# A change to a kernel

A Trainium2 kernel in raw Bass. Each change is traced through the code before it is run; then its result is given, and at the end why.

## The inputs

From the reference program:

~~~python
D_MODEL = 2048
BATCH = 1
SEQ = 512
DEPTH = 1
HEAD_DIM = 128
HEADS_PER_GROUP = 4
ATTN_GROUPS = ((128, 1), (512, 4), (2048, 16))
N_ATTN_HEADS = HEADS_PER_GROUP * len(ATTN_GROUPS)
ATTN_OUT_WIDTH = HEADS_PER_GROUP * HEAD_DIM
HQ = N_ATTN_HEADS * HEAD_DIM
SSM_WIDTH = D_MODEL // 2
SSM_GROUP = 16
SSM_GROUPS = SSM_WIDTH // SSM_GROUP
SSM_STATE = 64
D_FF = -(-8 * D_MODEL // (3 * 256)) * 256
IN_SIZES = (HQ, HQ, HQ, SSM_WIDTH, D_MODEL, D_MODEL)
IN_WIDTH = sum(IN_SIZES)
IN_SPLITS = tuple(int(i) for i in np.cumsum(IN_SIZES)[:-1])
EPS = 1e-6
DT_MIN = 1e-3
DT_MAX = 1e-1
kernel_name = 'hybrid_dilated_attn_s5_gated'
_drawn_inputs = setup_inputs
def setup_inputs(seed: int = 0) -> dict:
    key = jax.random.key(seed)
    ks = jax.random.split(key, 24)
    def nrm(k, shape, scale):
        return jax.random.normal(k, shape, jnp.float32) * scale
    def gain(k, n):
        return 1.0 + 0.02 * jax.random.normal(k, (DEPTH, n), jnp.float32)
    g, p, c = SSM_GROUPS, SSM_STATE, SSM_GROUP
    return {
        'x': nrm(ks[0], (BATCH, SEQ, D_MODEL), 1.0),
        'norm_mix_pre': gain(ks[1], D_MODEL),
        'w_in': nrm(ks[2], (DEPTH, D_MODEL, IN_WIDTH), D_MODEL ** -0.5),
        'w_attn_up': nrm(ks[3], (DEPTH, ATTN_OUT_WIDTH, D_MODEL), ATTN_OUT_WIDTH ** -0.5),
        'ssm_a_re': -0.5 + 0.01 * jax.random.normal(ks[4], (DEPTH, g, p), jnp.float32),
        'ssm_a_im': jnp.pi * jnp.arange(p, dtype=jnp.float32)[None, None, :] + 0.01 * jax.random.normal(ks[5], (DEPTH, g, p), jnp.float32),
        'ssm_log_dt': jax.random.uniform(ks[6], (DEPTH, g), jnp.float32, math.log(DT_MIN), math.log(DT_MAX)),
        'ssm_b_re': nrm(ks[7], (DEPTH, g, p, c), (2 * c) ** -0.5),
        'ssm_b_im': nrm(ks[8], (DEPTH, g, p, c), (2 * c) ** -0.5),
        'ssm_c_re': nrm(ks[9], (DEPTH, g, c, p), (2 * p) ** -0.5 * 4.0),
        'ssm_c_im': nrm(ks[10], (DEPTH, g, c, p), (2 * p) ** -0.5 * 4.0),
        'ssm_d': nrm(ks[11], (DEPTH, SSM_WIDTH), 1.0),
        'w_glu_v': nrm(ks[12], (DEPTH, SSM_WIDTH, D_MODEL), SSM_WIDTH ** -0.5),
        'w_glu_g': nrm(ks[13], (DEPTH, SSM_WIDTH, D_MODEL), SSM_WIDTH ** -0.5),
        'w_out': nrm(ks[14], (DEPTH, D_MODEL, D_MODEL), D_MODEL ** -0.5),
        'norm_mix_post': gain(ks[15], D_MODEL),
        'norm_ffn_pre': gain(ks[16], D_MODEL),
        'w_ffn_gate': nrm(ks[17], (DEPTH, D_MODEL, D_FF), D_MODEL ** -0.5),
        'w_ffn_up': nrm(ks[18], (DEPTH, D_MODEL, D_FF), D_MODEL ** -0.5),
        'w_ffn_down': nrm(ks[19], (DEPTH, D_FF, D_MODEL), D_FF ** -0.5),
        'norm_ffn_post': gain(ks[20], D_MODEL),
    }
def setup_inputs(seed=0):
    import zlib
    import numpy as np
    out = dict(_drawn_inputs(seed))
    spreads = {}
    factors = {'ssm_a_re': 8.0, 'norm_mix_post': 3.352, 'norm_ffn_pre': 3.499, 'norm_ffn_post': 4.975}
    for name, (base, spread) in spreads.items():
        noise = np.random.default_rng([zlib.crc32(name.encode()), seed]).standard_normal(out[name].shape)
        drawn = base * np.exp(spread * noise) if base else spread * noise
        out[name] = __import__('jax').numpy.asarray(drawn.astype(out[name].dtype))
    for name, factor in factors.items():
        out[name] = (out[name] * factor).astype(out[name].dtype)
    return out
~~~

## The kernel

This version passes the check below. Parts that the changes do not touch are left out, as marked.

~~~python
from contextlib import ExitStack
import math
import concourse.bass as bass
from concourse import mybir
F32 = mybir.dt.float32
F32R = mybir.dt.float32r
ALU = mybir.AluOpType
ACT = mybir.ActivationFunctionType
AX = mybir.AxisListType.X
P = 128
SEQ = 512
D = 2048
CLS = SEQ // P
KT = D // P
# ... lines 15 to 24 left out
NST = 64
# ... lines 26 to 28 left out
OG = HG // OCT
KPAD = (2 * L - 1) * CH
FF = 5632
FFG = FF // SEQ
# ... lines 33 to 42 left out
B_QKV = (16, 16 + N_QKV)
# ... lines 44 to 49 left out
MIX_UNITS = 2 * 7
UNITS = MIX_UNITS + 4 * (FFG - 1)
DN_USED = MIX_UNITS // 2 + 2 * (FFG - 1)
PROD0 = 4
LO0 = 8
DKT = FF // P
START = 2
# ... lines 57 to 63 left out
def build(nc, A, out):
    ctx = ExitStack()
    with ctx:
        def sem(name):
            return ctx.enter_context(nc.semaphore(name))
        base = 16512
# ... lines 70 to 75 stand in the diff
        w_lo = at_kb("w_lo", 88, [P, 2, 1024], F32R)
        ident = at_kb("ident", 96, [P, P])
        pen = at_kb("pen", 96.5, [P, P])
# ... lines 79 to 124 left out
        y_hi = at_kb("y_hi", 161, [P, SSM // P, SEQ], F32R)
        y_lo = at_kb("y_lo", 191.75, [P, SSM // P, SEQ], F32R)
        y_act = at_kb("y_act", 185, [P, 2, SEQ])
# ... lines 128 to 130 left out
        sq_t = at_kb("sq_t", 204, [P, SEQ])
        r_hi = [at_kb(f"r_hi{i}", 100 + 8 * i, [P, 1024], F32R) for i in range(4)]
        r_lo = [at_kb(f"r_lo{i}", 104 + 8 * i, [P, 1024], F32R) for i in range(4)]
        raw_b = at_kb("raw_b", 100, [P, 4, 1024])
        w_hi_b = at_kb("w_hi_b", 116, [P, 2, 1024], F32R)
        w_lo_b = at_kb("w_lo_b", 124, [P, 2, 1024], F32R)
# ... lines 137 to 142 stand in the diff
        p1_s = at_kb("p1_s", 204, [P, 2 * P])
        u2_s = at_kb("u2_s", 205, [P, 2 * P])
        q_s = at_kb("q_s", 206, [P, 2 * P])
        f_raw = at_kb("f_raw", 196, [P, 4, SEQ])
        f_hi = [at_kb(f"f_hi{i}", kb, [P, SEQ], F32R) for i, kb in enumerate((180, 188))]
        f_lo = [at_kb(f"f_lo{i}", kb, [P, SEQ], F32R) for i, kb in enumerate((182, 190))]
        e_hi = at_kb("e_hi", 132, [P, 4, 1024], F32R)
        e_lo = at_kb("e_lo", 148, [P, 4, 1024], F32R)
        ef_hi = at_kb("ef_hi", 164, [P, 4, SEQ], F32R)
        ef_lo = at_kb("ef_lo", 172, [P, 4, SEQ], F32R)
        o_gain = at_kb("o_gain", 0, [P, CLS, D])
        x2_b = at_kb("x2_b", 32, [P, CLS, D])
        o_sq = at_kb("o_sq", 100, [P, 4, SEQ])
# ... lines 156 to 161 stand in the diff
        mix_lo_b = at_kb("mix_lo_b", 169, [P, 2, 1024], F32R)
        mix_t_sum = at_kb("mix_t_sum", 177, [P, KT // 2, P])
        sg = [at_kb(f"sg{i}", kb, [P, 2, SEQ]) for i, kb in enumerate((181, 185))]
        mix_p1 = at_kb("mix_p1", 189, [P, 2 * P])
        mix_u2 = at_kb("mix_u2", 190, [P, 2 * P])
        mix_q = at_kb("mix_q", 140, [P, 2 * P])
        au_c = at_kb("au_c", 132, [P, 2, SEQ])
        gl_c = at_kb("gl_c", 136, [P, 2, SEQ])
        def by_kt(t):
            return t.rearrange("p (k n) -> p k n", n=P)
# ... lines 172 to 182 stand in the diff
                return 28 * g + 7 * (self.first + j - 4 * self.g0)
            def slot(self, j, p):
                return (7 * j + p + self.slot0) % 4
            def blocks(self, j):
                r = self.raws[j % 2][:, :, :].rearrange("p s (k f n) -> p (s k) f n", f=2, n=P)
                return {(kh, f): r[:, 8 * kh:8 * kh + 8, f, :] for kh in range(2) for f in range(2)}
# ... lines 189 to 198 stand in the diff
        u_d = nc.dram_tensor("u_d", [L, SSM, NCH], F32, kind="Internal").ap()
        g_d = nc.dram_tensor("g_d", [OCT, P, OG * 2 * P], F32, kind="Internal").ap()
        h_d = nc.dram_tensor("h_d", [OCT, P, OG * 2, (L + 1) * CH], F32, kind="Internal").ap()
        au_d = nc.dram_tensor("au_d", [P, KT, SEQ], F32, kind="Internal").ap()
        gl_d = nc.dram_tensor("gl_d", [P, KT, SEQ], F32, kind="Internal").ap()
        m_d = nc.dram_tensor("m_d", [P, KT, SEQ], F32, kind="Internal").ap()
        x2_d = nc.dram_tensor("x2_d", [P, CLS * D], F32, kind="Internal").ap()
        f_d = nc.dram_tensor("f_d", [DKT, P, SEQ], F32, kind="Internal").ap()
# ... lines 207 to 287 left out
        f_made = sem("f_made")
# ... lines 289 to 294 left out
        gl_stored = sem("gl_stored")
        m_made = sem("m_made")
# ... lines 297 to 313 left out
        product = sem("product")
        p1_copied = sem("p1_copied")
# ... lines 316 to 322 stand in the diff
        f_stored = [sem(f"f_stored{a}") for a in range(2)]
        f_in = [sem(f"f_in{s}") for s in range(4)]
# ... lines 325 to 330 left out
        def load(sp, m, quads, w, row_tiles, rows0, cols0, n):
            if not isinstance(rows0, int):
# ... lines 333 to 340 left out
        def split_hi(act, m, quads):
            act.wait_ge(landed[m % 4], 16 * (m // 4 + 1 + (MIX_UNITS // 2 if m >= B_WO else 0)) + 16 * quads)
# ... lines 343 to 348 left out
            if m == B_WO:
                act.wait_ge(product, PROD0 + 7 * MIX_UNITS - 1)
            if m == B_WO + 1:
                act.wait_ge(product, PROD0 + 7 * MIX_UNITS)
            nc.scalar.activation(w_hi[:, m % 2, :], raw[:, m % 4, :], ACT.Copy).then_inc(hi_ready, 1)
# ... lines 354 to 357 left out
        def piece_f(pe, m, quads, banks, x_hi, x_lo, kt0, first, last, halfway=None, halves=False):
            pe.wait_ge(lo_ready, m + 1 + 4 * quads)
            wh = w_hi[:, m % 2, :].rearrange("p (k n) -> p k n", n=256)
            wl = w_lo[:, m % 2, :].rearrange("p (k n) -> p k n", n=256)
            for k in range(4):
                for f in range(2):
                    cols = slice(f * P, f * P + P)
                    o = ps[:, 2 * banks + f, :]
                    nc.tensor.matmul(o, wh[:, k, cols], x_hi[:, kt0 + k, :], start=first and k == 0, stop=False,
                                     skip_group_check=halves)
                    nc.tensor.matmul(o, wh[:, k, cols], x_lo[:, kt0 + k, :], start=False, stop=False,
                                     skip_group_check=halves)
# ... lines 370 to 374 left out
        def piece_f_half(pe, m, h, wh, wl, kt0, first):
            pe.wait_ge(lo_ready, m + 1)
            wh = wh.rearrange("p (k n) -> p k n", n=256)
            wl = wl.rearrange("p (k n) -> p k n", n=256)
            toks = slice(2 * P * h, 2 * P * h + 2 * P)
            for k in range(4):
                for f in range(2):
                    cols = slice(f * P, f * P + P)
                    o = ps[:, f, toks]
                    nc.tensor.matmul(o, wh[:, k, cols], a_hi[:, kt0 + k, toks], start=first and k == 0, stop=False,
                                     skip_group_check=True)
                    nc.tensor.matmul(o, wh[:, k, cols], a_lo[:, kt0 + k, toks], start=False, stop=False,
                                     skip_group_check=True)
                    mm = nc.tensor.matmul(o, wl[:, k, cols], a_hi[:, kt0 + k, toks], start=False, stop=False,
                                          skip_group_check=True)
# ... lines 390 to 407 left out
        def last_mix_pieces(pe):
            for c in range(CLS):
                toks = slice(c * P, c * P + P)
                o = ps[:, c, :]
                for i in range(4):
# ... lines 413 to 415 left out
                    wh, wl = (w.rearrange("p (k n) -> p k n", n=512) for w in kept(m))
# ... lines 417 to 425 left out
        def piece_v(pe, m, quads, banks, kt0, first, last):
            pe.wait_ge(lo_ready, m + 1 + 4 * quads)
            wh = w_hi[:, m % 2, :].rearrange("p (k n) -> p k n", n=256)
            wl = w_lo[:, m % 2, :].rearrange("p (k n) -> p k n", n=256)
            for k in range(4):
                for c in range(CLS):
# ... lines 432 to 435 left out
                    nc.tensor.matmul(o, a_hi[:, kt0 + k, toks], wl[:, k, :], start=False, stop=False,
                                     skip_group_check=True)
# ... lines 438 to 440 left out
        def piece_t(pe, m, quads, bank0, x_hi, x_lo, kt0, first, last, before=None, done=None):
            pe.wait_ge(lo_ready, m + 1 + 4 * quads)
            wh = w_hi[:, m % 2, :].rearrange("p (k n) -> p k n", n=512)
# ... lines 444 to 457 left out
        def load_f(sp, n, groups, kt):
            if n < DKT and n % 2 == 0:
                sp.wait_ge(f_stored[n // 2 % 2], START + 16 * (n // 4) + 16)
            sp.wait_ge(f_lo_ready, F0 + n - 3 + 4 * groups)
            sp.dma_start(f_raw[:, n % 4, :], f_d[bass.ds(kt, 1)].rearrange("k p n -> p (k n)")).then_inc(f_in[n % 4], 16)
        def down_hi(act, n, groups):
            m = B_DN + n
            act.wait_ge(landed[n % 4], 16 * (m // 4 + DN_USED + 1) + 16 * groups)
            if n < 4:
                act.wait_ge(product, PROD0 + 7 * UNITS - 3 + n)
            else:
                act.wait_ge(piece_done, m - 3 + 4 * groups)
            if n == 0:
                act.wait_ge(unit_lo, LO0 + 7 * UNITS - 2)
            if n == 1:
                act.wait_ge(f_stored[0], START + 16 * FFG)
            nc.scalar.activation(FFN.hi[(n + 2) % 4], raw[:, n % 4, :], ACT.Copy).then_inc(hi_ready, 1)
# ... lines 475 to 482 left out
        def load_unit(sp, ph, g, j, w, cols):
            if not isinstance(cols, int):
                cols = sp.snap(cols)
            for i in range(4):
                if i == 0:
# ... lines 488 to 491 left out
                    sp.wait_ge(unit_lo, LO0 - 7 + ph.times7(g, j))
# ... lines 493 to 496 left out
        def unit_landed(eng, ph, g, j, kh):
            for i in (2 * kh, 2 * kh + 1):
                if j % 2:
                    eng.wait_ge(landed_b[i], 32 * g + 16 * (ph.used_b + 1 + j // 2 - 2 * ph.g0))
                else:
                    eng.wait_ge(landed[i], 32 * g + 16 * (ph.used + 1 + j // 2 - 2 * ph.g0))
        def operand(ph, j, i):
            b = ph.blocks(j)
            return (b[0, 0], b[1, 1], b[0, 0], b[0, 1], ph.t_sum[:, :, :], b[1, 0], b[1, 0])[i]
        def operand_hi(act, ph, g, j, i):
            if i in (0, 1):
                unit_landed(act, ph, g, j, i)
            if i in (2, 3, 4, 6):
                act.wait_ge(t_made, 4 * ph.at(g, j) + {4: 1, 3: 2, 2: 3, 6: 4}[i])
            act.wait_ge(product, ph.times7(g, j) + i + 1)
            nc.scalar.activation(by_kt(ph.hi[ph.slot(j, i)]), operand(ph, j, i), ACT.Copy).then_inc(unit_hi, 1)
        def operand_lo(dve, ph, g, j, i):
            slot = ph.slot(j, i)
            dve.wait_ge(unit_hi, ph.times7(g, j) + i + 1)
            nc.vector.tensor_tensor(by_kt(ph.lo[slot]), operand(ph, j, i), by_kt(ph.hi[slot]).bitcast(F32), ALU.subtract
# ... lines 517 to 528 stand in the diff
                if ph is MIX and j < 2:
                    pe.wait_ge(gl_made, 7 + j)
                    pe.wait_ge(gated, START + 9 + j)
            if p == 2:
                pe.wait_ge(q_made, u + START - 1)
            if p == 3:
                pe.wait_ge(c21_made, u + START - 1)
# ... lines 536 to 540 left out
            if p == 4:
                pe.wait_ge(u2_made, u + START + 1)
# ... lines 543 to 556 stand in the diff
        def f_split_hi(act, n, groups, dst):
            act.wait_ge(f_in[n % 4], 16 * (n // 4 + 1) + 16 * groups)
            nc.scalar.activation(dst, f_raw[:, n % 4, :], ACT.Copy).then_inc(f_hi_ready, 1)
        def f_split_lo(dve, n, groups, dst, hi):
            dve.wait_ge(f_hi_ready, n + 1 + 4 * groups)
            nc.vector.tensor_tensor(dst, f_raw[:, n % 4, :], hi.bitcast(F32), ALU.subtract).then_inc(f_lo_ready, 1)
        def end_split_hi(act, i, m):
            act.wait_ge(landed[m % 4], 16 * (m // 4 + DN_USED + 1))
            nc.scalar.activation(e_hi[:, i, :], raw[:, m % 4, :], ACT.Copy).then_inc(hi_ready, 1)
# ... lines 566 to 569 left out
        def piece_d(pe, n, groups, first, last, bank_free=None):
# ... lines 571 to 573 left out
            wh = FFN.hi[(n + 2) % 4].rearrange("p (d n) -> p d n", n=512)
# ... lines 575 to 587 left out
        def end_pieces(pe, n):
            for c in range(CLS):
                toks = slice(c * P, c * P + P)
                for d in range(2):
                    o = ps[:, 2 * c + d, :]
                    for i in range(4):
# ... lines 594 to 596 left out
                        wh = e_hi[:, i, :].rearrange("p (d n) -> p d n", n=512)[:, d, :]
# ... lines 598 to 738 left out
        def pe_qkv(pe, pr, g, between=None, ks=range(12)):
            for k in ks:
                m, quads, kt0, first, last = B_QKV[pr] + k, 3 * g, 4 * (k % 4), k % 4 == 0, k % 4 == 3
# ... lines 742 to 817 left out
        def pe_outputs(pe, b):
# ... lines 819 to 828 left out
            for e in range(OG):
                for gh in range(2):
                    g = group(b, gh, e)
                    nc.tensor.matmul(out(gh, e), u_all[:, g, :], t_q[b // 2][:, g % 16, :], start=e == 0, stop=False,
                                     skip_group_check=True)
# ... lines 834 to 848 left out
        def _(pe):
            pe.wait_ge(const, 1)
            pe.wait_ge(gain_in, 32)
            nc.tensor.transpose(ps[:, 7, 0:2 * KT], gain_rows[:, :], ident[0:2 * KT, 0:2 * KT]).then_inc(gain_tr, 1)
# ... lines 853 to 862 left out
            for it in range(2):
                for k in range(0 if it else 2, 8):
                    if k % 4 == 0:
                        pe.wait_ge(u_copied, START - 1 + 2 * it + k // 4)
                    piece_f(pe, B_U + k, 2 * it, k // 4, a_hi, a_lo, 4 * (k % 4), k % 4 == 0, k % 4 == 3,
                            halves=it == 0 and k < 4)
# ... lines 869 to 908 left out
                    for p in range(7):
                        unit_product(pe, MIX, g, j, p)
# ... lines 911 to 917 stand in the diff
                    pe.wait_ge(mrg_lo, (0, 1, 2, 4, 6, 7).index(k) + 1)
# ... lines 919 to 925 stand in the diff
                piece_t(pe, B_WO + k, 0, 4 * (1 - k // 8 % 2), a_hi, a_lo, 2 * (k % 8), k % 8 == 0, k % 8 == 7)
            last_mix_pieces(pe)
# ... lines 928 to 941 left out
            for k in range(4, 16):
                if k % 8 == 0:
                    pe.wait_ge(silu, START + k // 8)
                if k % 8 == 4:
                    pe.wait_ge(f_made, START + k // 8)
                piece_f(pe, B_FF + k, 0, k // 4 % 2, a_hi, a_lo, 4 * (k % 4), k % 4 == 0, k % 4 == 3)
# ... lines 948 to 951 left out
            def down_bank_free(c, d):
# ... lines 953 to 962 stand in the diff
                for k in range(4):
                    piece_d(pe, DKT * h + k, 0, k == 0, False, None if k else
                            (lambda c, d: pe.wait_ge(out_gained, 2 * c + d + 1)) if h else down_bank_free)
# ... lines 966 to 1007 left out
        def act_tables(act, half, k):
            if k in (3, 5, 7, 9):
# ... lines 1010 to 1013 left out
                nc.scalar.activation(g_st[:, :, :, :].rearrange("p a b n -> p (a b n)"), pair(3),
                                     ACT.Copy).then_inc(g_copied, 1)
                act.wait_ge(g_copied, b + 1)
                act.dma_start(g_d[b], g_st[:, :, :, :].rearrange("p a b n -> p (a b n)")).then_inc(g_stored, 16)
            if k == 10:
                act.wait_ge(k_copied, 4 * half + 4)
# ... lines 1020 to 1024 left out
        def act_qkv(act, pr, g, after=None, ks=range(1, 13)):
# ... lines 1026 to 1062 left out
        def _(act):
# ... lines 1064 to 1100 left out
            for it in range(2):
                for k in range(1, 9):
# ... lines 1103 to 1106 left out
                    if k % 4 == 0:
# ... lines 1108 to 1116 left out
                        for f in range(2):
                            row = 512 * it + 256 * s + P * f
# ... lines 1119 to 1139 left out
            def act_gelu(t):
# ... lines 1141 to 1147 left out
                nc.scalar.activation(y_hi[:, t, :], y_act[:, t % 2, :], ACT.Copy).then_inc(gelu_hi, 1)
            for k in range(1, 9):
# ... lines 1150 to 1153 left out
                nc.scalar.activation(mrg[:, 2 * k - 2:2 * k, :].rearrange("p a n -> p (a n)"), pair((k - 1) % 2),
                                     ACT.Copy).then_inc(au_copied, 1)
                for t in GELU_AT[k - 1]:
                    act_gelu(t)
            def gate_glu(it):
                if it == 1:
                    act.wait_ge(merge_step, START + 3)
                if it >= 2:
                    act.wait_ge(gl_stored, 16 * (it - 1))
                act.wait_ge(piece_done, B_Y0 + 4 * it + 4)
                nc.scalar.activation(sig_g[:, :], pair(2 * ((it + 1) % 2) + 1), ACT.Sigmoid).then_inc(gated, 1)
            def gate_sum_hi(c, i):
# ... lines 1166 to 1175 left out
                nc.scalar.activation(o, t[:, :, :], ACT.Copy).then_inc(gs_hi_ready, 1)
            def mrg_split_hi(i):
                a, b = MRG_RUNS[i]
                if i in (0, 3):
                    act.wait_ge(mrg_in[i // 3], 16)
                    act.wait_ge(product, PROD0 + 7 * MIX_UNITS - (2, 0)[i // 3])
                if i == 5:
                    act.wait_ge(m_made, 7)
                nc.scalar.activation(a_hi[:, a:b, :], mrg[:, a:b, :], ACT.Copy).then_inc(mrg_hi, 1)
            for k in range(1, 32):
# ... lines 1186 to 1188 left out
                if k >= 8:
                    c = (k - 8) // 12
                    if k - 7 - 12 * c in (4, 6, 7, 10):
                        gate_sum_hi(c, (4, 6, 7, 10).index(k - 7 - 12 * c))
# ... lines 1193 to 1195 left out
            operand_hi(act, MIX, 0, 0, 1)
            operand_hi(act, MIX, 0, 0, 2)
# ... lines 1198 to 1204 stand in the diff
                    act.wait_ge(c21_made, START + u + 1)
                    o = sg[j % 2][:, 0, quad[1]]
                nc.scalar.activation(o, o, ACT.Sigmoid).then_inc(gate_sig, 1)
            def mix_product(g, j, p, first, last):
                u = MIX.at(g, j)
                if p < 4:
                    operand_hi(act, MIX, g, j, p + 3)
                elif not last:
                    operand_hi(act, MIX, *((g, j + 1) if j < 3 else (g + 1, 0)), p - 4)
                if p < 2 and not first:
                    gate_sigmoids(u - 1, j + 1, p)
                if p == 1:
# ... lines 1217 to 1222 stand in the diff
                    split_hi(act, B_WO, 0)
                if p == 6:
                    act.wait_ge(product, PROD0 + MIX.times7(g, j) + 6)
                    if j >= 2:
                        act.wait_ge(m_made, 2 * g + 1)
                    elif not (isinstance(g, int) and g == 0):
                        act.wait_ge(m_made, 2 * g)
                    nc.scalar.activation(sg[j % 2][:, 0, quad[0]], unit_bank(j, "X"), ACT.Sigmoid).then_inc(c11_read, 1)
# ... lines 1231 to 1282 left out
            def store_f(g, a):
                act.wait_ge(f_made, START + 2 * g + a + 1)
                dst = f_d[bass.ds(4 * g + 2 * a, 2)] if not isinstance(g, int) else f_d[4 * g + 2 * a:4 * g + 2 * a + 2]
                act.dma_start(dst.rearrange("k p n -> p k n"), f_t[:, a, :, :]).then_inc(f_stored[a], 16)
            def sum_split_hi(n):
                act.wait_ge(sum_made, n + 1)
                if n < 3:
                    nc.scalar.activation(s_hi[:, n], s_tmp[:, (3, 0, 2)[n]], ACT.Copy).then_inc(sum_hi, 1)
                else:
                    nc.scalar.activation(a_hi[:, k1, quad[1]], s_tmp[:, 1], ACT.Copy).then_inc(sum_hi, 1)
            for k in range(4, 16):
# ... lines 1294 to 1296 left out
                if k in (4, 12):
                    act.wait_ge(x2_spilled, 16)
                    act.wait_ge(piece_done, B_FF + k)
                    act.wait_ge(f_made, START + k // 8)
                    nc.scalar.activation(f_sg[:, :, :].rearrange("p a n -> p (a n)"), pair(0), ACT.Silu
                                         ).then_inc(silu, 1)
                if k in (7, 8, 13):
                    sum_split_hi((7, 8, 13).index(k))
# ... lines 1305 to 1309 left out
            act.wait_ge(piece_done, B_FF + 16)
            sum_split_hi(3)
# ... lines 1312 to 1318 stand in the diff
                    act.wait_ge(c21_made, START + u + 1)
                    o = f_sg[:, 0, quad[1]]
                nc.scalar.activation(o, o, ACT.Silu).then_inc(gate_act, 1)
            def act_product(g, j, p, last):
                u = FFN.at(g, j)
                if p < 4:
                    operand_hi(act, FFN, g, j, p + 3)
                elif j < 3:
                    operand_hi(act, FFN, g, j + 1, p - 4)
                elif not last:
                    operand_hi(act, FFN, g + 1, 0, p - 4)
                elif p < 6:
# ... lines 1331 to 1338 left out
                    store_f(g, 0)
                if p == 1:
# ... lines 1341 to 1346 stand in the diff
                    if j % 2 == 0:
                        act.wait_ge(f_made, START + 2 * g + a)
                        nc.scalar.activation(f_sg[:, 0, quad[0]], unit_bank(j, "X"), ACT.Silu).then_inc(c11_read, 1)
                    else:
                        act.wait_ge(f_stored[a], START + 16 * g)
                        nc.scalar.activation(f_t[:, a, 0, quad[0]], unit_bank(j, "X"), ACT.Copy).then_inc(c11_read, 1)
# ... lines 1353 to 1402 left out
        def _(dve):
# ... lines 1404 to 1476 left out
            def dve_attention(pr, next_m=None):
                n0 = 8 * pr
                for t in range(2, 8 + 4):
# ... lines 1480 to 1483 left out
                    if t >= 4:
# ... lines 1485 to 1487 left out
                        tt(at_lo[:, 2 * pr + h, qs], ps[:, 6 + t % 2, 0:P], at_hi[:, 2 * pr + h, qs].bitcast(F32),
# ... lines 1489 to 1497 left out
                return prm[:, i, :]
# ... lines 1499 to 1505 stand in the diff
            dve.sem_inc(unit_lo, LO0)
            nc.vector.memset(smx[:, 0, 0:1], 1.0).then_inc(warm, 1)
            dve.wait_ge(gain_tr, 1)
            nc.vector.tensor_copy(gain_t[:, :, :].rearrange("p a k -> p (a k)"), ps[:, 7, 0:2 * KT]
# ... lines 1510 to 1556 left out
            def skips():
# ... lines 1558 to 1563 left out
                nc.vector.memset(ps[:, 6:8, 0:P], 0.0).then_inc(k_bank, 1)
# ... lines 1565 to 1588 left out
            def dve_outputs(b):
                dve.wait_ge(y_made, b + 1)
                for gh in range(2):
                    ph = slice(NST * gh, NST * gh + NST)
                    half = slice(NST * (b % 2), NST * (b % 2) + NST)
# ... lines 1594 to 1617 left out
            def gate_sums(c, step):
# ... lines 1619 to 1623 left out
                def low(o, t, hi, i):
                    dve.wait_ge(gs_hi_ready, n + i + 1)
                    tt(o, t[:, :, :], hi.bitcast(F32), ALU.subtract).then_inc(gs_lo_ready, 1)
# ... lines 1627 to 1666 left out
            def block_sum(ph, g, j, name):
                b = ph.blocks(j)
                n = 4 * ph.at(g, j)
                if name == 1:
                    unit_landed(dve, ph, g, j, 0)
                    tt(ph.t_sum[:, :, :], b[0, 1], b[0, 0], ALU.subtract).then_inc(t_made, 1)
# ... lines 1673 to 1677 left out
                    tt(b[0, 0], b[0, 1], b[0, 0], ALU.add).then_inc(t_made, 1)
                if name == 4:
# ... lines 1680 to 1687 stand in the diff
                dve.wait_ge(gate_sig, 2 * u + 2)
                dve.wait_ge(c11_read, START + u + 1)
                tt(gl_c[:, :, :], gl_c[:, :, :], sg[1][:, :, :], ALU.mult).then_inc(gl_scaled, 1)
                dve.wait_ge(gl_scaled, 2 * g + (j // 2 + 1))
                dve.wait_ge(au_scaled, 2 * g + (j // 2 + 1))
                tt(out, au_c[:, :, :], gl_c[:, :, :], ALU.add).then_inc(m_made, 1)
            def merge_attention(g, j):
                u = MIX.at(g, j)
                dve.wait_ge(au_in, 32 * g + 16 * (j // 2 + 1))
                dve.wait_ge(gate_sig, 2 * u)
                dve.wait_ge(c11_read, START + u)
                tt(au_c[:, :, :], au_c[:, :, :], sg[0][:, :, :], ALU.mult).then_inc(au_scaled, 1)
            def mix_product(g, j, p, first, last):
# ... lines 1701 to 1708 left out
                if p == 2:
# ... lines 1710 to 1712 left out
                    elif not first:
                        merge_ssm(*((g, j - 1) if j else (g - 1, 3)), au_c[:, :, :])
                if p == 3:
                    dve.wait_ge(product, PROD0 + MIX.times7(g, j) + 3)
                    dve.wait_ge(p1_copied, START + u + 1)
                    tt(MIX.u2[:, :], MIX.p1[:, :], unit_bank(j, "Y"), ALU.add).then_inc(u2_made, 1)
                    operand_lo(dve, MIX, g, j, 5)
# ... lines 1720 to 1741 stand in the diff
                    else:
                        mrg_split_lo(1)
                        split_lo(dve, B_WO, 0)
            def out_gain(d):
# ... lines 1746 to 1750 left out
                tt(o_t[:, :, cols], ps[:, b:b + 4, :], gain_b[:, cols].unsqueeze(1).broadcast_to([P, CLS, 512]),
                   ALU.mult).then_inc(o_copied, 1)
            def mrg_split_lo(i):
                a, b = MRG_RUNS[i]
                dve.wait_ge(mrg_hi, i + 1)
                tt(a_lo[:, a:b, :], mrg[:, a:b, :], a_hi[:, a:b, :].bitcast(F32), ALU.subtract).then_inc(mrg_lo, 1)
# ... lines 1757 to 1791 left out
            def mix_gain(c):
                dve.wait_ge(mix_sq, 12 + c + 1)
                cols = slice(3 * SEQ, 4 * SEQ)
                tt(o_t[:, c, cols], ps[:, c, :], gain_b[:, cols], ALU.mult).then_inc(mix_gained, 1)
# ... lines 1796 to 1840 left out
            def gained(c, d):
                cols = slice(512 * d, 512 * d + 512)
                tt(o_gain[:, c, cols], ps[:, 2 * c + d % 2, :], gain_o[:, cols], ALU.mult).then_inc(out_gained, 1)
            def sum_split_lo(n):
                dve.wait_ge(sum_hi, n + 1)
                if n < 3:
                    tt(s_lo[:, n], s_tmp[:, (3, 0, 2)[n]], s_hi[:, n].bitcast(F32), ALU.subtract).then_inc(sum_lo, 1)
# ... lines 1848 to 1850 left out
            def sums(k):
# ... lines 1852 to 1869 left out
                if k == 10:
                    link(tt(t[2], a_hi[:, k2, quad[0]].bitcast(F32), a_lo[:, k2, quad[0]].bitcast(F32), ALU.add))
                if k == 11:
                    tt(t[2], t[2], t[3], ALU.subtract).then_inc(sum_made, 2)
# ... lines 1874 to 1883 stand in the diff
                dve.wait_ge(c21_made, START + u + 1)
                dve.wait_ge(gate_act, 4 * g + 2 * a - 2)
                tt(f_t[:, a, :, :], f_t[:, a, :, :], f_sg[:, :, :], ALU.mult).then_inc(f_made, 1)
            def dve_product(g, j, p, last):
                u = FFN.at(g, j)
                first = isinstance(g, int) and g == 1 and j == 0
                ng, nj = (g, j + 1) if j < 3 else (g + 1, 0)
                end = last and j == 3
                if p == 0:
                    operand_lo(dve, FFN, g, j, 2)
                    if not first:
                        c21(*((g, j - 1) if j else (g - 1, 3)))
                if p == 1:
                    operand_lo(dve, FFN, g, j, 3)
                    if not first and j % 2 == 0:
# ... lines 1899 to 1901 left out
                if p == 3:
                    dve.wait_ge(product, PROD0 + FFN.times7(g, j) + 3)
                    dve.wait_ge(p1_copied, START + u + 1)
                    tt(u2_s[:, :], p1_s[:, :], unit_bank(j, "Y"), ALU.add).then_inc(u2_made, 1)
                    operand_lo(dve, FFN, g, j, 5)
# ... lines 1907 to 1928 stand in the diff
                    else:
                        down_lo(dve, 1, 0)
            def group0(k):
                if k in (8, 16):
# ... lines 1933 to 1935 left out
                    tt(f_t[:, a, :, :].rearrange("p a n -> p (a n)"), pair(1),
                       f_sg[:, :, :].rearrange("p a n -> p (a n)"), ALU.mult).then_inc(f_made, 1)
# ... lines 1938 to 2009 left out
        def _(pool):
# ... lines 2011 to 2063 left out
            def tables(half):
                for q in range(4):
                    b = 4 * half + q
                    g0 = OG * b
# ... lines 2068 to 2097 left out
            def biases(pr):
                for h in range(2):
                    if pr:
                        pool.wait_ge(biased, 8)
                    u7, u2 = bias[:, h, 0:7, :], bias[:, h, 7:9, :]
# ... lines 2103 to 2217 left out
~~~

## The check

Each version is built for the chip and then run in the instruction-level simulator with its race detector on. The run must end, and the outputs must be finite and agree with the reference within bounds. A version can fail by a data race, a semaphore race, a deadlock, NaN or inf, wrong values, a read of memory that it has not written, or a refusal by the build. The simulator fills memory that was never written with NaN and refuses most reads of bytes that still belong to an earlier tile.

## Change 1, to the kernel above

~~~diff
--- before.py
+++ after.py
@@ -70,6 +70,7 @@
         def at_kb(name, kb, shape, dt=F32):
             return nc.alloc_sbuf_tensor_at(name, shape, dt, offset=base + int(kb * 1024))
         a_hi = at_kb("a_hi", 0, [P, KT, SEQ], F32R)
+        a_both = at_kb("a_both", 0, [P, 2, KT, SEQ], F32R)
         a_lo = at_kb("a_lo", 32, [P, KT, SEQ], F32R)
         raw = at_kb("raw", 64, [P, 4, 1024])
         w_hi = at_kb("w_hi", 80, [P, 2, 1024], F32R)
@@ -137,6 +138,7 @@
         s_tmp = at_kb("s_tmp", 100, [P, 4, KT // 2, 2 * P])
         s_hi = at_kb("s_hi", 132, [P, 3, KT // 2, 2 * P], F32R)
         s_lo = at_kb("s_lo", 156, [P, 3, KT // 2, 2 * P], F32R)
+        s_both = at_kb("s_both", 132, [P, 2, 3, KT // 2, 2 * P], F32R)
         t_sum = at_kb("t_sum", 180, [P, KT // 2, P])
         f_sg = at_kb("f_sg", 184, [P, 2, SEQ])
         f_t = at_kb("f_t", 188, [P, 2, 2, SEQ])
@@ -156,6 +158,7 @@
         gain_o = at_kb("gain_o", 108, [P, D])
         gs_hi = [at_kb(f"gs_hi{i}", kb, [P, KT // 2, 2 * P], F32R) for i, kb in enumerate((100, 116, 144))]
         gs_lo = [at_kb(f"gs_lo{i}", kb, [P, KT // 2, 2 * P], F32R) for i, kb in enumerate((108, 124, 152))]
+        gs_both = [at_kb(f"gs_both{i}", kb, [P, 2, KT // 2, 2 * P], F32R) for i, kb in enumerate((100, 116, 144))]
         gs_tmp = [at_kb(f"gs_tmp{i}", kb, [P, KT // 4, 2 * P]) for i, kb in enumerate((177, 181, 185, 132))]
         mix_raw_b = at_kb("mix_raw_b", 191.75, [P, 4, 1024])
         mix_hi_b = at_kb("mix_hi_b", 161, [P, 2, 1024], F32R)
@@ -172,11 +175,13 @@
         quad = [slice(0, 2 * P), slice(2 * P, 4 * P)]
         k1, k2 = slice(0, KT // 2), slice(KT // 2, KT)
         class Units:
-            def __init__(self, first, g0, slot0, used, used_b, raws, hi, lo, t_sum, p1, u2, q, sums_hi, sums_lo):
+            def __init__(self, first, g0, slot0, used, used_b, raws, hi, lo, t_sum, p1, u2, q, sums_hi, sums_lo,
+                         sums_both):
                 self.first, self.g0, self.slot0, self.used, self.used_b = first, g0, slot0, used, used_b
                 self.raws, self.hi, self.lo, self.t_sum, self.p1, self.u2, self.q = raws, hi, lo, t_sum, p1, u2, q
                 self.x_hi, self.x_lo = ([x[:, k1, quad[0]], *sums, x[:, k1, quad[1]], x[:, k2, quad[0]],
                                          x[:, k2, quad[1]]] for x, sums in ((a_hi, sums_hi), (a_lo, sums_lo)))
+                self.x_both = {1: sums_both[0], 3: sums_both[2], 6: a_both[:, :, k2, quad[1]]}
             def at(self, g, j):
                 return 4 * g + (self.first + j - 4 * self.g0)
             def times7(self, g, j):
@@ -189,10 +194,12 @@
         def two(t):
             return [t[:, i, :] for i in range(2)]
         MIX = Units(0, 0, 0, B_WO // 4, 0, (raw, mix_raw_b), two(w_hi) + two(mix_hi_b), two(w_lo) + two(mix_lo_b),
-                    mix_t_sum, mix_p1, mix_u2, mix_q, [t[:, :, :] for t in gs_hi], [t[:, :, :] for t in gs_lo])
+                    mix_t_sum, mix_p1, mix_u2, mix_q, [t[:, :, :] for t in gs_hi], [t[:, :, :] for t in gs_lo],
+                    [t[:, :, :, :] for t in gs_both])
         FFN = Units(MIX_UNITS, 1, 2, (B_FF + 16) // 4 + MIX_UNITS // 2, MIX_UNITS // 2, (raw, raw_b),
                     two(w_hi) + two(w_hi_b), two(w_lo) + two(w_lo_b), t_sum, p1_s, u2_s, q_s,
-                    [s_hi[:, i] for i in (2, 0, 1)], [s_lo[:, i] for i in (2, 0, 1)])
+                    [s_hi[:, i] for i in (2, 0, 1)], [s_lo[:, i] for i in (2, 0, 1)],
+                    [s_both[:, :, i] for i in (2, 0, 1)])
         ps = ctx.enter_context(nc.psum_tensor("ps", [P, 8, 512], F32))
         def pair(p):
             return ps[:, 2 * p:2 * p + 2, :].rearrange("p b n -> p (b n)")
@@ -316,7 +323,9 @@
         u2_made = sem("u2_made")
         q_made = sem("q_made")
         c11_read = sem("c11_read")
-        c12_made = sem("c12_made")
+        zw_copied = sem("zw_copied")
+        zw_made = sem("zw_made")
+        c21_half = sem("c21_half")
         c21_made = sem("c21_made")
         c22_made = sem("c22_made")
         gate_act = sem("gate_act")
@@ -517,12 +526,21 @@
                                     ).then_inc(unit_lo, 1)
         def unit_bank(j, name):
             return ps[:, 4 * ((j + 1) % 2) + "XZYW".index(name), 0:2 * P]
+        def unit_bank_halves(j, name):
+            return ps[:, 4 * ((j + 1) % 2) + "XZYW".index(name), :].rearrange("p (a n) -> p a n", a=2)
+        def unit_zw(j, half):
+            b = 4 * ((j + 1) % 2)
+            return ps[:, b + 1:b + 4:2, quad[half]]
+        def halves(row):
+            return row.rearrange("p (t n) -> p t n", t=2)
+        def both_halves(t):
+            return t.unsqueeze(1).broadcast_to([P, 2, 2 * P])
         def unit_product(pe, ph, g, j, p):
             u = ph.at(g, j)
             pe.wait_ge(unit_lo, LO0 + ph.times7(g, j) + p + 1)
             if p == 0:
                 pe.wait_ge(c11_read, u + START - 1)
-                pe.wait_ge(c12_made, u + START - 1)
+                pe.wait_ge(zw_made, u + START - 1)
                 if ph is FFN and j == 1:
                     pe.wait_ge(silu, START + 2)
                     pe.wait_ge(f_made, START + 2)
@@ -543,14 +561,20 @@
             if p == 5:
                 pe.wait_ge(p1_copied, u + START + 1)
             if p == 6:
-                pe.wait_ge(c22_made, u + START + 1)
+                pe.wait_ge(zw_made, u + START + 1)
             o = unit_bank(j, "XZYWYXW"[p])
             slot = ph.slot(j, p)
             wh, wl = by_kt(ph.hi[slot]), by_kt(ph.lo[slot])
+            wide = unit_bank_halves(j, "XZYWYXW"[p])
             for k in range(KT // 2):
-                nc.tensor.matmul(o, wh[:, k, :], ph.x_hi[p][:, k, :], start=p < 4 and k == 0, stop=False,
-                                 skip_group_check=True)
-                nc.tensor.matmul(o, wh[:, k, :], ph.x_lo[p][:, k, :], start=False, stop=False, skip_group_check=True)
+                if p in ph.x_both:
+                    nc.tensor.matmul(wide, wh[:, k, :], ph.x_both[p][:, :, k, :], start=p < 4 and k == 0, stop=False,
+                                     skip_group_check=True)
+                else:
+                    nc.tensor.matmul(o, wh[:, k, :], ph.x_hi[p][:, k, :], start=p < 4 and k == 0, stop=False,
+                                     skip_group_check=True)
+                    nc.tensor.matmul(o, wh[:, k, :], ph.x_lo[p][:, k, :], start=False, stop=False,
+                                     skip_group_check=True)
                 mm = nc.tensor.matmul(o, wl[:, k, :], ph.x_hi[p][:, k, :], start=False, stop=k == KT // 2 - 1,
                                       skip_group_check=True)
             mm.then_inc(product, 1)
@@ -911,7 +935,7 @@
             for j in range(2):
                 for p in range(7):
                     unit_product(pe, MIX, 3, j, p)
-            pe.wait_ge(c12_made, START + MIX_UNITS - 1)
+            pe.wait_ge(zw_made, START + MIX_UNITS - 1)
             pe.wait_ge(c21_made, START + MIX_UNITS - 1)
             for k in range(28):
                 if k in (0, 1, 2, 4, 6, 7):
@@ -919,7 +943,7 @@
                 if k == 8:
                     pe.wait_ge(m_made, 7)
                     pe.wait_ge(c11_read, START + MIX_UNITS)
-                    pe.wait_ge(c12_made, START + MIX_UNITS)
+                    pe.wait_ge(zw_made, START + MIX_UNITS)
                     pe.wait_ge(c21_made, START + MIX_UNITS)
                 if k % 8 == 0:
                     pe.wait_ge(o_copied, START - 1 + k // 8)
@@ -953,10 +977,10 @@
                 if c >= 2:
                     pe.wait_ge(c21_made, START + UNITS - 1)
                     pe.wait_ge(c11_read, START + UNITS - 1)
-                    pe.wait_ge(c12_made, START + UNITS - 1)
+                    pe.wait_ge(zw_made, START + UNITS - 1)
                     pe.wait_ge(q_made, START + UNITS - 1)
                 elif c == 0:
-                    pe.wait_ge((c11_read, c12_made)[d], START + UNITS)
+                    pe.wait_ge((c11_read, zw_made)[d], START + UNITS)
                 else:
                     pe.wait_ge((q_made, c21_made)[d], START + UNITS)
             for h in range(2):
@@ -1198,7 +1222,6 @@
             gate_glu(7)
             def gate_sigmoids(u, j, part):
                 if part == 0:
-                    act.wait_ge(c12_made, START + u + 1)
                     act.wait_ge(c22_made, START + u + 1)
                     o = sg[j % 2][:, 1, :]
                 else:
@@ -1217,6 +1240,15 @@
                     act.wait_ge(product, PROD0 + MIX.times7(g, j) + 1)
                     act.wait_ge(q_made, START + u)
                     nc.scalar.activation(MIX.p1[:, :], unit_bank(j, "X"), ACT.Copy).then_inc(p1_copied, 1)
+                if p == 4:
+                    act.wait_ge(product, PROD0 + MIX.times7(g, j) + 4)
+                    if first and j == 0:
+                        act.wait_ge(gl_stored, 16 * 7)
+                    if j >= 2:
+                        act.wait_ge(m_made, 2 * g + 1)
+                    elif not (isinstance(g, int) and g == 0):
+                        act.wait_ge(m_made, 2 * g)
+                    nc.scalar.activation(halves(sg[j % 2][:, 1, :]), unit_zw(j, 1), ACT.Copy).then_inc(zw_copied, 1)
                 if p == 5 and last:
                     mrg_split_hi(0)
                     mrg_split_hi(1)
@@ -1312,7 +1344,6 @@
             def gate_rest(g, j, part):
                 u = FFN.at(g, j)
                 if part == 0:
-                    act.wait_ge(c12_made, START + u + 1)
                     act.wait_ge(c22_made, START + u + 1)
                     o = f_sg[:, 1, :]
                 else:
@@ -1341,6 +1372,16 @@
                     act.wait_ge(product, PROD0 + FFN.times7(g, j) + 1)
                     act.wait_ge(q_made, START + u)
                     nc.scalar.activation(p1_s[:, :], unit_bank(j, "X"), ACT.Copy).then_inc(p1_copied, 1)
+                if p == 4:
+                    a = j // 2
+                    act.wait_ge(product, PROD0 + FFN.times7(g, j) + 4)
+                    if j % 2 == 0:
+                        act.wait_ge(f_made, START + 2 * g + a)
+                        row = f_sg[:, 1, :]
+                    else:
+                        act.wait_ge(f_stored[a], START + 16 * g)
+                        row = f_t[:, a, 1, :]
+                    nc.scalar.activation(halves(row), unit_zw(j, 1), ACT.Copy).then_inc(zw_copied, 1)
                 if p == 6:
                     a = j // 2
                     act.wait_ge(product, PROD0 + FFN.times7(g, j) + 6)
@@ -1499,7 +1540,7 @@
             for free in (u_copied, u_stored[0], u_stored[1], q_copied, k_act, v_copied, gated, merge_step,
                          o_copied, silu, f_made, f_stored[0], f_stored[1]):
                 dve.sem_inc(free, START)
-            for free in (p1_copied, u2_made, q_made, c11_read, c12_made, c21_made, c22_made):
+            for free in (p1_copied, u2_made, q_made, c11_read, zw_made, c21_made, c22_made):
                 dve.sem_inc(free, START)
             dve.sem_inc(f_lo_ready, F0)
             dve.sem_inc(product, PROD0)
@@ -1680,8 +1721,11 @@
                     dve.wait_ge(t_made, n + 3)
                     tt(b[1, 0], b[1, 0], b[0, 0], ALU.subtract).then_inc(t_made, 1)
             def mix_c21(u, j):
+                o = sg[j % 2][:, 0, quad[1]]
                 dve.wait_ge(product, PROD0 + 7 * u + 7)
-                tt(sg[j % 2][:, 0, quad[1]], MIX.u2[:, :], unit_bank(j, "W"), ALU.add).then_inc(c21_made, 1)
+                tt(o, MIX.u2[:, :], unit_bank(j, "W"), ALU.add).then_inc(c21_half, 1)
+                dve.wait_ge(c21_half, u + 1)
+                tt(o, o, unit_bank_halves(j, "W")[:, 1, :], ALU.add).then_inc(c21_made, 1)
             def merge_ssm(g, j, out):
                 u = MIX.at(g, j)
                 dve.wait_ge(gl_in, 32 * g + 16 * (j // 2 + 1))
@@ -1720,22 +1764,25 @@
                     block_sum(MIX, g, j, 4)
                 if p == 4:
                     operand_lo(dve, MIX, g, j, 6)
+                    dve.wait_ge(product, PROD0 + MIX.times7(g, j) + 4)
+                    dve.wait_ge(zw_copied, u + 1)
+                    row = halves(sg[j % 2][:, 1, :])
+                    tt(row, row, unit_zw(j, 0), ALU.add).then_inc(zw_made, 1)
                     if not last:
                         block_sum(MIX, *nxt, 1)
                 if p == 5:
                     dve.wait_ge(product, PROD0 + MIX.times7(g, j) + 5)
-                    if first:
-                        dve.wait_ge(gl_stored, 16 * 7)
                     tt(MIX.q[:, :], MIX.p1[:, :], unit_bank(j, "Y"), ALU.add).then_inc(q_made, 1)
                     dve.wait_ge(q_made, START + u + 1)
-                    tt(sg[j % 2][:, 1, quad[1]], MIX.q[:, :], unit_bank(j, "W"), ALU.add).then_inc(c22_made, 1)
+                    dve.wait_ge(zw_made, START + u + 1)
+                    row = halves(sg[j % 2][:, 1, :])
+                    tt(row, row, both_halves(MIX.q[:, :]), ALU.add).then_inc(c22_made, 1)
                     if not last:
                         operand_lo(dve, MIX, *nxt, 0)
                         block_sum(MIX, *nxt, 3)
                     else:
                         mrg_split_lo(0)
                 if p == 6:
-                    tt(sg[j % 2][:, 1, quad[0]], MIX.q[:, :], unit_bank(j, "Z"), ALU.add).then_inc(c12_made, 1)
                     if not last:
                         operand_lo(dve, MIX, *nxt, 1)
                         block_sum(MIX, *nxt, 2)
@@ -1874,10 +1921,15 @@
                 if k == 13:
                     sum_split_lo(2)
             def unit_out(j, f, th):
-                return (f_t[:, j // 2] if j % 2 else f_sg[:, :])[:, f, quad[th]]
+                return unit_row(j, f)[:, quad[th]]
+            def unit_row(j, f):
+                return (f_t[:, j // 2] if j % 2 else f_sg[:, :])[:, f, :]
             def c21(g, j):
+                u, o = FFN.at(g, j), unit_out(j, 0, 1)
                 dve.wait_ge(product, PROD0 + FFN.times7(g, j) + 7)
-                tt(unit_out(j, 0, 1), u2_s[:, :], unit_bank(j, "W"), ALU.add).then_inc(c21_made, 1)
+                tt(o, u2_s[:, :], unit_bank(j, "W"), ALU.add).then_inc(c21_half, 1)
+                dve.wait_ge(c21_half, u + 1)
+                tt(o, o, unit_bank_halves(j, "W")[:, 1, :], ALU.add).then_inc(c21_made, 1)
             def gate_times_up(g, j):
                 u, a = FFN.at(g, j), j // 2
                 dve.wait_ge(c11_read, START + u + 1)
@@ -1907,22 +1959,25 @@
                     block_sum(FFN, g, j, 4)
                 if p == 4:
                     operand_lo(dve, FFN, g, j, 6)
+                    dve.wait_ge(product, PROD0 + FFN.times7(g, j) + 4)
+                    dve.wait_ge(zw_copied, u + 1)
+                    row = halves(unit_row(j, 1))
+                    tt(row, row, unit_zw(j, 0), ALU.add).then_inc(zw_made, 1)
                     if not end:
                         block_sum(FFN, ng, nj, 1)
                 if p == 5:
                     dve.wait_ge(product, PROD0 + FFN.times7(g, j) + 5)
                     tt(q_s[:, :], p1_s[:, :], unit_bank(j, "Y"), ALU.add).then_inc(q_made, 1)
                     dve.wait_ge(q_made, START + u + 1)
-                    if j % 2:
-                        dve.wait_ge(f_stored[j // 2], START + 16 * g)
-                    tt(unit_out(j, 1, 1), q_s[:, :], unit_bank(j, "W"), ALU.add).then_inc(c22_made, 1)
+                    dve.wait_ge(zw_made, START + u + 1)
+                    row = halves(unit_row(j, 1))
+                    tt(row, row, both_halves(q_s[:, :]), ALU.add).then_inc(c22_made, 1)
                     if not end:
                         operand_lo(dve, FFN, ng, nj, 0)
                         block_sum(FFN, ng, nj, 3)
                     else:
                         down_lo(dve, 0, 0)
                 if p == 6:
-                    tt(unit_out(j, 1, 0), q_s[:, :], unit_bank(j, "Z"), ALU.add).then_inc(c12_made, 1)
                     if not end:
                         operand_lo(dve, FFN, ng, nj, 1)
                         block_sum(FFN, ng, nj, 2)
~~~

### Trace

1. Hunks in order.
- `a_both` at 0, `s_both` at 132 and `gs_both` at 100/116/144 KiB are new names over the existing hi/lo pairs.
- `Units` gains `x_both` for products 1, 3 and 6.
- Semaphore `c12_made` goes; `zw_copied`, `zw_made` and `c21_half` come.
- Helpers `unit_bank_halves`, `unit_zw`, `halves` and `both_halves` are added.
- `unit_product` uses a 512-column matmul over hi and lo; its p=0 and p=6 waits change.
- PE waits before the W_O pieces and in `down_bank_free` are renamed.
- ScalarE gains a p=4 copy of the right halves of Z and W for MIX and FFN, and loses the `c12_made` waits.
- VectorE presets `zw_made`; c21 becomes two adds; a p=4 add appears; p=5 adds q to both halves; the p=6 c12 add goes; the `gl_stored` and `f_stored` waits leave VectorE.

2. Do the aliases match? `a_hi` holds 16*512*4 = 32768 bytes, so `a_lo` at 32 KiB is exactly index 1 of `a_both`. `s_hi` holds 3*8*256*4 = 24 KiB: 132+24 = 156, where `s_lo` starts. A `gs_hi` holds 8 KiB: 100→108, 116→124, 144→152. `x_hi` runs [x k1 q0, sums0, sums1, sums2, x k1 q1, x k2 q0, x k2 q1], so indices 1, 3 and 6 match `sums_both[0]`, `sums_both[2]` and `a_both[:, :, k2, quad[1]]`. FFN order (2, 0, 1) is kept. No new bytes are taken.

3. Matmul legality. `x_both[p][:, :, k, :]` is [P,2,256], with an outer step of 8192, 6144 or 2048 elements, all below 32768. The output is 512 fp32, one 2 KiB bank, and 512 moving columns is the limit the Trainium skill gives. Left gets wh*hi, right wh*lo; `wl` times hi then adds on the left. Z and W are therefore left plus right.

4. Accumulate bits. At p=1 and p=3, k=0, the wide matmul has `start` and covers the bank, so every column is overwritten and its bit set; the `wl` matmul adds on the left. p=6 has no start and adds to both halves of W. The Trainium skill's PSUM page says `first_mm` clears the whole bank: Z and W lie alone in theirs, so nothing of X or Y is cleared. The right half never gets `stop=True`; that page says `last_mm` has no observable effect, and every call carries `skip_group_check=True`.

5. Arithmetic. `unit_zw` picks b+1 and b+3: banks 5,7 for even j and 1,3 for odd, Z then W. ScalarE copies the right halves into row quads 0 and 1, VectorE adds the left ones, and p=5 adds q to both: Z+q in quad 0 and W+q in quad 1, as the old c12 and c22. c21 is u2 + W left + W right after p=6. Each VectorE add takes one PSUM tensor at most; the q add takes two SBUF inputs on all 128 partitions. The row copy and the row adds are [P,2,256] throughout.

6. PSUM ordering within a unit. Could p=6 write W while it is read? ScalarE's copy waits `product` at PROD0+7u+4, so p=3 is done; VectorE then waits `zw_copied` u+1; PE p=6 waits `zw_made` u+START+1. Copy, add and p=6 are chained. PE meanwhile writes Y (p=4) and X (p=5), other banks.

7. Reuse by unit u+2. p=0 waits `zw_made` (u+2)+START-1 = START+u+1, which covers Z; p=3 waits `c21_made` START+u+1, now signalled by the second add, covering both W halves. Y keeps `q_made`, X keeps `c11_read`.

8. Did `c12_made` imply more? It came after q and c22; `zw_made` comes before them. Before the W_O pieces, unit 12 (banks 4–7) also needs its Y read finished: `c21_made` at START+13 comes from a VectorE add after q of unit 12. At k=8, `c21_made` START+14 does this for unit 13. In `down_bank_free`, c=0,d=1 is bank 1, the last Z, read only by the copy and the `zw_made` add; bank 2 has `q_made`, bank 3 `c21_made`. All covered.

9. Counts. `zw_copied` and `c21_half` start at 0 and are awaited at u+1; MIX gives 0..13 and FFN(1,0) gives 4+14-4 = 14, so they continue without a gap. `zw_made` is preset to START and awaited at START+u+1. Each has one incrementing engine.

10. MIX row 1 is now written by ScalarE at p=4, earlier than before. Readers are the multiplies that precede `m_made`. Unit (0,0): no merge yet, and the copy waits `gl_stored` 112, the threshold VectorE used. Unit (1,0): waits `m_made` 2, groups 0's two merges. Unit (1,2): waits 3, the merge of pair (1,0),(1,1). Last unit (3,1): waits 6. The final merge waits for `gl_scaled` and `au_scaled`, so both sg buffers are free.

11. Does `gs_tmp` at 181 and 185 still have VectorE readers at unit 0? The copy follows product p=3, which follows `unit_lo` LO0+4 from VectorE. The placement of the `low` calls against those subtractions is left out. The buffers for `sums` 0..2 are consumed by p=1..3, whose operands had to be ready, so nothing printed opens a race here.

12. Deadlock at p=4? ScalarE first does `operand_hi` of the next unit's operand 0 (product 7u+PROD0+4, and a load whose printed wait is `unit_lo` LO0+7u), then waits `m_made`. For even j, that merge is in VectorE's p=2, needing `gate_sig` from ScalarE p=0,1 and `c11_read` from the previous p=6. VectorE's p=4 first needs `unit_hi` 7u+7, issued by ScalarE at p=3. No cycle.

13. FFN rows. Even j waits `f_made` START+2g+a: for (1,0) START+2, group 0's multiplies; for (1,2) START+3, made by VectorE's p=1. Odd j waits `f_stored[a]` START+16g before writing `f_t`. VectorE lost that wait, yet its adds and c21 follow `zw_copied`, which follows ScalarE's wait. The store's exact place is left out; p=6 already has this wait, and the stored pair belongs to group g-1, with `f_made` given by `group0` or at an even unit's p=1.

14. Last FFN unit: ScalarE's p=4 runs the down work before the copy. `down_hi(0)` needs `unit_lo` LO0+7*UNITS-2 = LO0+7u+5, reached when VectorE subtracts operand 4 at p=2, and `product` 7u+4+PROD0. Neither needs the copy.

15. q and p1 reuse: p1 waits `q_made`; q's rewrite follows its reader on VectorE with the `c21_half` wait between them. `c21_half` orders the two c21 adds, `zw_made` the row adds.

16. No fault found. The riskiest access is ScalarE's early write into the gate rows with VectorE's store waits removed; `dve.wait_ge(zw_copied, u + 1)` together with the `m_made`, `f_made` and `f_stored` waits closes it. Residual risk sits in left-out lines and in the unstopped right halves. The forecast is a pass.

Verdict before the run: it passes the check (chance of passing: 88 in 100).

### Result

The version read memory that it had not written, or went out of bounds.

~~~text
RuntimeError: Attempt to read data for sbuf tensor gs_both0_158 (id: 115) accessed memory that's potentially conflicting with
  - gs_hi0_152 (line 71, 
~~~

## Trying a fix

The message refuses a read of `gs_both0` because its bytes still belong to `gs_hi0`; line 71 is the allocation in `at_kb`, and the text is cut after it. The change allocates `gs_both` at 100, 116 and 144 KiB over the existing `gs_hi` and `gs_lo`. The MIX operands are written under those older names, while product 1 of the first unit reads `x_both[1]`, which is `sums_both[0]`, hence `gs_both0`. The added `gs_both` line and the wide matmul set it off: matching addresses do not transfer ownership. `s_both` repeats the slip for FFN products 1 and 3, and `a_both` for product 6. Repair needs one allocation per pair for writes and reads. Making the hi and lo names views of it covers left-out users too and keeps the wide matmul.

~~~diff
--- before.py
+++ after.py
@@ -70,7 +70,6 @@
         def at_kb(name, kb, shape, dt=F32):
             return nc.alloc_sbuf_tensor_at(name, shape, dt, offset=base + int(kb * 1024))
-        a_hi = at_kb("a_hi", 0, [P, KT, SEQ], F32R)
         a_both = at_kb("a_both", 0, [P, 2, KT, SEQ], F32R)
-        a_lo = at_kb("a_lo", 32, [P, KT, SEQ], F32R)
+        a_hi, a_lo = a_both[:, 0, :, :], a_both[:, 1, :, :]
         raw = at_kb("raw", 64, [P, 4, 1024])
         w_hi = at_kb("w_hi", 80, [P, 2, 1024], F32R)
@@ -137,7 +136,6 @@
         w_lo_b = at_kb("w_lo_b", 124, [P, 2, 1024], F32R)
         s_tmp = at_kb("s_tmp", 100, [P, 4, KT // 2, 2 * P])
-        s_hi = at_kb("s_hi", 132, [P, 3, KT // 2, 2 * P], F32R)
-        s_lo = at_kb("s_lo", 156, [P, 3, KT // 2, 2 * P], F32R)
         s_both = at_kb("s_both", 132, [P, 2, 3, KT // 2, 2 * P], F32R)
+        s_hi, s_lo = s_both[:, 0, :, :, :], s_both[:, 1, :, :, :]
         t_sum = at_kb("t_sum", 180, [P, KT // 2, P])
         f_sg = at_kb("f_sg", 184, [P, 2, SEQ])
@@ -157,7 +155,7 @@
         o_sq = at_kb("o_sq", 100, [P, 4, SEQ])
         gain_o = at_kb("gain_o", 108, [P, D])
-        gs_hi = [at_kb(f"gs_hi{i}", kb, [P, KT // 2, 2 * P], F32R) for i, kb in enumerate((100, 116, 144))]
-        gs_lo = [at_kb(f"gs_lo{i}", kb, [P, KT // 2, 2 * P], F32R) for i, kb in enumerate((108, 124, 152))]
         gs_both = [at_kb(f"gs_both{i}", kb, [P, 2, KT // 2, 2 * P], F32R) for i, kb in enumerate((100, 116, 144))]
+        gs_hi = [t[:, 0, :, :] for t in gs_both]
+        gs_lo = [t[:, 1, :, :] for t in gs_both]
         gs_tmp = [at_kb(f"gs_tmp{i}", kb, [P, KT // 4, 2 * P]) for i, kb in enumerate((177, 181, 185, 132))]
         mix_raw_b = at_kb("mix_raw_b", 191.75, [P, 4, 1024])
~~~

Every split now writes through the tensor that the wide matmul reads, for all three families, so the ownership conflict goes. Addresses, strides, counts and space are unchanged. The names become access patterns, and the printed uses slice or bitcast them, which access patterns allow. Left-out uses might need a tensor instead. The wide matmuls and the unstopped right halves have not yet run and could hide a second fault. A pass is more likely than not. Chance of passing: 77 in 100.

The patched version passed the check.

The pass confirms that one allocation per hi/lo pair cures the fault for the check, and that the wide matmuls with unstopped right halves are accepted; it was not run on a chip. Addresses and order stay as they were, so the patch only quiets the check, and nothing of the change is given up. The cause states two likely things as fact: the message names no instruction, so product 1 of the first unit is likely, and the lines that choose the destination of the gate-sum splits are left out. The `s_both` and `a_both` hunks were not tested alone.

## Why change 1 failed

The deciding rule comes from the check and the message: bytes belong to the tensor that wrote them, and most reads under another tensor's name are refused even at equal addresses, as this one was. Before the change, products 1, 3 and 6 read `ph.x_hi[p]` and `ph.x_lo[p]`, the names that the splits filled, so no read crossed allocations.

A chip takes a start address and steps, the Trainium skill's SBUF page says. 8 KiB from 100 is 108, where the low half begins, and product 1 already read both halves after the same waits, so this read alone does no harm there (not run).

On a chip. Only the checker objects to this; by the code and the pages no harm to the result on a chip follows (not run).

The trace in hindsight. Step 2 stopped short. It checked that "`a_lo` at 32 KiB is exactly index 1 of `a_both`", and the same for `s_both` and `gs_both`, then closed with "No new bytes are taken". Those statements are right, but it never asked whether a read under the new names is allowed.

The check states that the simulator "refuses most reads of bytes that still belong to an earlier tile", and `at_kb` makes a separate tensor per call through `nc.alloc_sbuf_tensor_at`. Asking who writes under the names `gs_both`, `s_both` and `a_both` would have found, in the printed lines, only reads through `self.x_both`.

Step 16 therefore ranked the ScalarE gate-row write as the riskiest access, when the newly named operand was. Its "No fault found" and its forecast of a pass were false. The unstopped right halves that it listed as residual risk are still there in the patched version, which passed.

To carry over. When a change adds a second raw SBUF allocation over live tensors, check that the bytes read under the new name were last written under that name. Equal byte addresses do not satisfy this simulator, while views sliced from one allocation do.
